# A change to a kernel

A Trainium2 kernel in raw Bass. Each change is traced through the code before it is run; then its result is given, and at the end why.

## The inputs

From the reference program:

~~~python
D_MODEL = 1024
BATCH = 1
SEQ = 256
DEPTH = 2
N_META = 16
Q_BLOCK = 128
ROPE_THETA = 500000.0
RMS_EPS = 1e-6
MLA_HEADS = 8
MLA_NOPE = 64
MLA_ROPE = 32
MLA_V = 64
MLA_Q_RANK = 384
MLA_KV_RANK = 256
DIFF_HEADS = 4
DIFF_DH = 64
DIFF_ROPE = DIFF_DH // 4
D_FF = -(-(8 * D_MODEL) // (3 * 256)) * 256
COL_Q_LAT = MLA_Q_RANK
COL_KV_LAT = MLA_KV_RANK
COL_K_ROPE = MLA_ROPE
COL_DIFF_Q = DIFF_HEADS * 2 * DIFF_DH
COL_DIFF_K = DIFF_HEADS * 2 * DIFF_DH
COL_DIFF_V = DIFF_HEADS * 2 * DIFF_DH
COL_GATE_A = D_MODEL
COL_GATE_B = D_MODEL
IN_COLS = COL_Q_LAT + COL_KV_LAT + COL_K_ROPE + COL_DIFF_Q + COL_DIFF_K + COL_DIFF_V + COL_GATE_A + COL_GATE_B
kernel_name = "hybrid_mla_diffattn_gated_block"
_drawn_inputs = setup_inputs
def setup_inputs(seed: int = 0) -> dict:
    key = jax.random.key(seed)
    ks = jax.random.split(key, 20)
    f32 = jnp.float32
    def w(k, shape, fan_in):
        return jax.random.normal(k, shape, f32) * (fan_in ** -0.5)
    def gain(k, shape):
        return 1.0 + 0.02 * jax.random.normal(k, shape, f32)
    return {
        "x": jax.random.normal(ks[0], (BATCH, SEQ, D_MODEL), f32),
        "meta_tokens": jax.random.normal(ks[1], (N_META, D_MODEL), f32),
        "norm_mix_pre": gain(ks[2], (DEPTH, D_MODEL)),
        "norm_mix_post": gain(ks[3], (DEPTH, D_MODEL)),
        "norm_ffn_pre": gain(ks[4], (DEPTH, D_MODEL)),
        "norm_ffn_post": gain(ks[5], (DEPTH, D_MODEL)),
        "w_in": w(ks[6], (DEPTH, D_MODEL, IN_COLS), D_MODEL),
        "mla_q_norm": gain(ks[7], (DEPTH, MLA_Q_RANK)),
        "mla_kv_norm": gain(ks[8], (DEPTH, MLA_KV_RANK)),
        "mla_w_uq": w(ks[9], (DEPTH, MLA_Q_RANK, MLA_HEADS * (MLA_NOPE + MLA_ROPE)), MLA_Q_RANK),
        "mla_w_ukv": w(ks[10], (DEPTH, MLA_KV_RANK, MLA_HEADS * (MLA_NOPE + MLA_V)), MLA_KV_RANK),
        "w_o_mla": w(ks[11], (DEPTH, MLA_HEADS * MLA_V, D_MODEL), MLA_HEADS * MLA_V),
        "diff_lambda": 0.1 * jax.random.normal(ks[12], (DEPTH, 4, DIFF_DH), f32),
        "diff_subln": gain(ks[13], (DEPTH, 2 * DIFF_DH)),
        "w_o_diff": w(ks[14], (DEPTH, DIFF_HEADS * 2 * DIFF_DH, D_MODEL), DIFF_HEADS * 2 * DIFF_DH),
        "w_out": w(ks[15], (DEPTH, D_MODEL, D_MODEL), D_MODEL),
        "w_gate_up": w(ks[16], (DEPTH, D_MODEL, 2 * D_FF), D_MODEL),
        "w_down": w(ks[17], (DEPTH, D_FF, D_MODEL), D_FF),
    }
def setup_inputs(seed=0):
    import zlib
    import numpy as np
    out = dict(_drawn_inputs(seed))
    spreads = {}
    factors = {'norm_ffn_post': 3.379,
     'mla_q_norm': 8.0,
     'mla_kv_norm': 7.302,
     'diff_lambda': 8.0,
     'diff_subln': 7.788}
    for name, (base, spread) in spreads.items():
        noise = np.random.default_rng([zlib.crc32(name.encode()), seed]).standard_normal(out[name].shape)
        drawn = base * np.exp(spread * noise) if base else spread * noise
        out[name] = __import__('jax').numpy.asarray(drawn.astype(out[name].dtype))
    for name, factor in factors.items():
        out[name] = (out[name] * factor).astype(out[name].dtype)
    return out
~~~

## The kernel

This version passes the check below. Parts that the changes do not touch are left out, as marked.

~~~python
import concourse.bass as bass
from concourse import mybir
from contextlib import ExitStack
import math
import numpy as np
P = 128
D_MODEL, SEQ, DEPTH, N_META = 1024, 256, 2, 16
TOK = SEQ + N_META
MLA_HEADS, NOPE, ROPE, MLA_V = 8, 64, 32, 64
Q_RANK, KV_RANK = 384, 256
DIFF_HEADS, DIFF_DH = 4, 64
DIFF_ROPE = DIFF_DH // 4
D_FF = -(-(8 * D_MODEL) // (3 * 256)) * 256
THETA, EPS = 500000.0, 1e-6
MLA_SCALE = 1.0 / math.sqrt(NOPE + ROPE)
DIFF_SCALE = 1.0 / math.sqrt(DIFF_DH)
LAM_INIT = [0.8 - 0.6 * math.exp(-0.3 * l) for l in range(DEPTH)]
MASKED = -1e30
KC = D_MODEL // P
QC, KVC = Q_RANK // P, KV_RANK // P
FC = D_FF // P
HW = NOPE + ROPE
DOWN_SPLIT = (6, 6, 5, 5)
SLOT = 8 * P
RING, RAW, AHEAD, BANKS = 8, 4, 6, 4
HI_AHEAD = AHEAD + 1
CH = [(0, 16), (16, 144), (144, 272)]
KEYS = [(0, 128), (128, 256), (256, 272)]
B0, B1, A0, A1 = 0, 272, 272, 416
HEAD_SUMS = 448
UNITS = DIFF_HEADS + MLA_HEADS
MAPS = 2 * DIFF_HEADS + MLA_HEADS
def first_map(u):
    return 2 * u if u < DIFF_HEADS else u + DIFF_HEADS
def token_chunks(t0):
    return [c for c in CH if c[0] >= t0]
NORMS = 7
PRE_MIX, NQ, NKV, NDIFF, POST_MIX, PRE_FFN, POST_FFN = range(NORMS)
PE_ADDS = {PRE_MIX, POST_MIX, PRE_FFN, POST_FFN}
LAST_NORM = NORMS * DEPTH - 1
CHUNKS = {PRE_MIX: KC, NQ: QC, NKV: KVC, POST_MIX: KC, PRE_FFN: KC, POST_FFN: KC}
ENDS = {"lat": [1] * 6, "dq": [1] * 4, "dk": [1] * 4, "dv": [1] * 4, "uq": [2, 2, 2], "ukv": [4, 4],
        "gate": [1] * 16, "oa": [2] * 4, "ob": [2] * 4, "out": [1] * 8, "gu": [1] * (2 * FC),
        "down": [0, 0, 0, 1] * KC}
TURNS = [("uq", 0), ("dv", 0), ("uq", 1), ("dv", 1), ("uq", 2), ("dv", 2), ("ukv", 0), ("dv", 3), ("ukv", 1)]
O_DQ = Q_RANK + KV_RANK + ROPE
O_DK = O_DQ + DIFF_HEADS * 2 * DIFF_DH
O_DV = O_DK + DIFF_HEADS * 2 * DIFF_DH
O_G = O_DV + DIFF_HEADS * 2 * DIFF_DH
G_MIXPRE, G_MIXPOST, G_FFNPRE, G_FFNPOST, G_Q, G_KV, G_SUB = 0, 8, 16, 24, 32, 35, 37
GAINS = 38
C_ID, C_MASK, C_MASKM, C_COSD, C_SIND, C_COSM, C_SINM = 0, 128, 256, 512, 784, 1056, 1328
C_ALL = 1600
class Plan:
    def __init__(self):
        self.slot, self.tile, self.name_of = {}, {}, []
        self.slot_done, self.tile_done = [], []
# ... lines 58 to 75 left out
        for l in range(DEPTH):
            for k in range(NORMS):
                if k in CHUNKS:
                    K = l * NORMS + k
# ... lines 80 to 87 left out
def build_trunk(nc: bass.Bass, xT, weights, gains, lam_in, consts, outT):
    f32, f32r, bf16 = mybir.dt.float32, mybir.dt.float32r, mybir.dt.bfloat16
    ALU, ACT, AX = mybir.AluOpType, mybir.ActivationFunctionType, mybir.AxisListType
    plan = Plan()
    ctx = ExitStack()
    with ctx:
        base = -(-nc.sbuf_base // 32) * 32
        def place(at, tensors):
            made = []
            for name, shape, dt in tensors:
                size = int(np.prod(shape[1:])) * (2 if dt == bf16 else 4)
                made.append(nc.alloc_sbuf_tensor_at(name, shape, dt, offset=at))
                at += -(-size // 32) * 32
            return made, at
# ... lines 102 to 115 left out
        (q_t, dqk, v_tok, gates), at = place(att0, [
            ("q_t", [P, MLA_HEADS, TOK], f32), ("dqk_t", [P, 8, TOK], f32),
            ("v_tok", [P, 3, 1024], f32), ("gates", [P, 16, TOK], f32)])
        gates_last_at = at - 4 * TOK
        k_t = nc.alloc_sbuf_tensor_at("k_t", [P, MLA_HEADS, TOK], f32, offset=base + 4 * (RAW + 2 * RING) * SLOT + 3 * 4 * KC * TOK)
        lat_at = at
        (lat_hi, lat_lo), at = place(lat_at, [("lat_hi", [P, QC + KVC, TOK], f32r), ("lat_lo", [P, QC + KVC, TOK], f32r)])
        (e_t, pt, pt_edge, ptm), _ = place(lat_at, [("e_t", [P, 2, 416], f32), ("pt", [P, 2, 384], f32), ("pt_edge", [16, 2, 32], f32),
                                                    ("ptm", [16, UNITS, 16], f32)])
        assert _ <= at
        v_at = at
        (kv_t, dv_t), at = place(v_at, [("kv_t", [P, MLA_HEADS, TOK], f32), ("dv_t", [P, DIFF_HEADS, TOK], f32)])
        (am_hi, am_lo, od), _ = place(v_at, [("am_hi", [P, 4, TOK], f32r), ("am_lo", [P, 4, TOK], f32r),
                                             ("od", [P, DIFF_HEADS, TOK], f32)])
        assert _ <= at
        (b_t,), at = place(at, [("b_t", [P, 4, TOK], f32)])
        (pm,), _ = place(lat_tmp_at, [("pm", [16, 3, 256], f32)])
        (maskmb,), _ = place(gates_last_at, [("maskmb", [16, 256], bf16)])
# ... lines 134 to 137 left out
        (od_hi, od_lo), _ = place(dqk_at, [("od_hi", [P, 4, TOK], f32r), ("od_lo", [P, 4, TOK], f32r)])
        (ff_hi, ff_lo, gbuf, ubuf, sbuf_, pbuf), _ = place(att0, [
            ("ff_hi", [P, FC, TOK], f32r), ("ff_lo", [P, FC, TOK], f32r), ("gbuf", [P, 2, TOK], f32),
            ("ubuf", [P, 2, TOK], f32), ("sbuf", [P, 2, TOK], f32), ("pbuf", [P, 2, TOK], f32)])
        assert _ <= nc.sbuf_usable_end
        ident = cst[:, 0:P]
# ... lines 144 to 150 left out
        rec = [small[:, 32 + 12 * i:44 + 12 * i] for i in range(2)]
# ... lines 152 to 159 left out
        ps = [ctx.enter_context(nc.psum_tensor(f"bank{i}", [P, 512], f32)) for i in range(8)]
        def sem(name):
            return ctx.enter_context(nc.semaphore(name))
# ... lines 163 to 168 left out
        pe_done, tile_free = sem("pe_done"), sem("tile_free")
# ... lines 170 to 172 left out
        norm_sum, norm_std, norm_rec, norm_bc, norm_ready = (sem(n) for n in ("norm_sum", "norm_std", "norm_rec", "norm_bc", "norm_ready"))
        r_ready, h_hi, h_lo = sem("r_ready"), sem("h_hi_ready"), sem("h_lo_ready")
        lat_ready_hi, lat_ready_lo = sem("lat_hi_ready"), sem("lat_lo_ready")
        rope_in, rope_done, kr_ready = sem("rope_in"), sem("rope_done"), sem("kr_ready")
        k_copied, q_placed = sem("k_copied"), sem("q_placed")
        v_ready, v_copied = sem("v_ready"), sem("v_copied")
        meta_half, meta_scores, meta_shift, meta_exp = (sem(n) for n in ("meta_half", "meta_scores", "meta_shift", "meta_exp"))
        meta_probs, meta_pt, meta_copied = sem("meta_probs"), sem("meta_pt"), sem("meta_copied")
        scores_ready, negmax_ready, exp_ready, probs_ready = (sem(n) for n in ("scores_ready", "negmax_ready", "exp_ready", "probs_ready"))
        pt_ready, pt_copied, pv_ready, out_hi, out_copied = (sem(n) for n in ("pt_ready", "pt_copied", "pv_ready", "out_hi", "out_copied"))
        od_squared, od_ready, od_hi_ready, od_lo_ready = sem("od_squared"), sem("od_ready"), sem("od_hi_ready"), sem("od_lo_ready")
        sig_ready, mix_ready, mix_hi, mix_lo = sem("sig_ready"), sem("mix_ready"), sem("mix_hi"), sem("mix_lo")
        silu_done, ff_prod, ff_hi_ready, ff_lo_ready = sem("silu_done"), sem("ff_prod"), sem("ff_hi_ready"), sem("ff_lo_ready")
        block = ctx.enter_context(nc.Block())
        def T0(l):
            return 0 if l < DEPTH - 1 else N_META
        def boundary_from(b):
            return N_META if b >= 2 * DEPTH - 1 else 0
        @block.sync
        def _(sp):
            def load(n, width, i=None, per=0):
                m = n if i is None else n + per * i
                if n >= RAW:
                    sp.wait_ge(lo_ready, m - RAW + 1)
                src = weights[bass.ds(m * P, P), 0:width] if i is not None else weights[m * P:(m + 1) * P, 0:width]
                sp.dma_start(w_raw[:, n % RAW, 0:width], src).then_inc(raw_in[n % RAW], 16)
# ... lines 199 to 233 left out
        def _(act):
            def split(n, i=None, per=0):
                if n >= plan.slots:
                    return
                u, v = (0, 0) if i is None else (per * i, 4 * per * i)
                act.wait_ge(raw_in[n % RAW], 16 * (n // RAW + (n % RAW >= 2)) + v)
                if n >= RING:
                    act.wait_ge(pe_done, plan.slot_done[n - RING] + u)
                act.activation(w_hi[:, n % RING, :], w_raw[:, n % RAW, :], ACT.Copy).then_inc(hi_ready, 1)
            def square(K, c, src, t0):
                if c == 0:
                    if K >= 2:
                        act.wait_ge(norm_sum, K - 1)
                    dst = acc[:, K % 2, t0:]
                else:
                    if plan.sq_free[K, c]:
                        how, value = plan.sq_free[K, c]
                        act.wait_ge(sq_added if how == "add" else norm_sum, value)
                    dst = sq[:, plan.sq_place[K, c], t0:]
                act.activation(dst, src, ACT.Square).then_inc(sq_ready, 1)
            def root(K, bank, width, t0, heads=1, col=0):
                act.wait_ge(norm_sum, K + 1)
                if K >= 2:
                    act.wait_ge(norm_rec, K - 1)
                n = heads * len(token_chunks(t0))
                act.activation(std[K % 2][:, 0:n], ps[bank][:, col:col + n], ACT.Sqrt, bias=eps, scale=1.0 / width).then_inc(norm_std, 1)
            def boundary(b, K, g, l):
                t0 = boundary_from(b)
                for c in range(KC):
                    act.wait_ge(r_ready, KC * (b - 1) + c + 1)
                    act.activation(hh[:, c, t0:], r[:, c, t0:], ACT.Copy, scale=gain[:, l, g + c:g + c + 1]).then_inc(h_hi, 1)
                    square(K, c, r[:, c, t0:], t0)
# ... lines 266 to 268 left out
            def first_hi(*chunks):
                for c in chunks:
                    act.wait_ge(x_in[c // 2], 16)
                    act.activation(hh[:, c, :], r[:, c, :], ACT.Copy, scale=gain[:, 0, G_MIXPRE + c:G_MIXPRE + c + 1]).then_inc(h_hi, 1)
            def quarter_split(q):
                act.wait_ge(half_in[q // 2], 16)
                cols = slice(q * SLOT // 4, (q + 1) * SLOT // 4)
                act.activation(w_hi[:, 0:2, cols], w_raw[:, 0:2, cols], ACT.Copy).then_inc(hi_ready if q == 3 else quarter_hi, 2 if q == 3 else 1)
            def first_squares(*chunks):
                for c in chunks:
                    square(0, c, r[:, c, :], 0)
# ... lines 280 to 293 left out
            for l in range(DEPTH):
                t0, K0 = T0(l), NORMS * l
                S = lambda name, i=0: plan.slot[l, name, i]
                TL = lambda name, i=0: plan.tile[l, name, i]
# ... lines 298 to 300 left out
                for i in range(6):
# ... lines 302 to 306 left out
                    if l and i == 0:
                        act.wait_ge(pt_ready, UNITS * l)
                    act.activation(lat_hi[:, i, c0:], lat[:, i % 2, c0:], ACT.Copy,
                                   scale=gain[:, l, G_Q + i:G_Q + i + 1]).then_inc(lat_ready_hi, 1)
# ... lines 311 to 320 left out
                root(K0 + NKV, 6, KV_RANK, 0)
                act.wait_ge(rope_done, 4 * l + 1)
                act.activation(k_t[64:96, :, :], krope[64:96, None, :].to_broadcast([32, MLA_HEADS, TOK]), ACT.Copy).then_inc(kr_ready, 1)
                for n in range(S("dq") + 4, S("dk") + 4):
                    split(n + HI_AHEAD)
                for st, i in TURNS:
                    split(S(st, i) + HI_AHEAD)
                    if (st, i) == ("dv", 2):
                        act.wait_ge(rope_done, 4 * (l + 1))
                        for q in range(4):
                            act.activation(q_t[64:96, q::4, t0:], q_rot[32 * q:32 * q + 32, :, t0:], ACT.Copy).then_inc(q_placed, 1)
                    if st == "ukv":
                        for h in range(4 * i, 4 * i + 4):
                            act.wait_ge(tile_free, TL("ukv", h) + 1)
                            act.activation(k_t[0:64, h, :], kv_t[0:64, h, :], ACT.Copy).then_inc(k_copied, 1)
                def v_evac(g):
                    act.wait_ge(v_ready, 3 * l + g + 1)
                    for c, (a, b) in enumerate(KEYS):
                        n = b - a
                        if g == 0:
                            act.activation(v_tok[0:n, c, 0:512], ps[4 + c][0:n, :], ACT.Copy).then_inc(v_copied, 1)
                        else:
                            act.activation(v_tok[0:n, c, 512 + 256 * (g - 1):768 + 256 * (g - 1)], ps[4 + c][0:n, 0:256], ACT.Copy).then_inc(v_copied, 1)
                def exps(u):
                    maps = [(4, 0, 0), (5, 1, 2)] if u < DIFF_HEADS else [(4 + u % 2, u % 2, 0)]
                    scale = DIFF_SCALE if u < DIFF_HEADS else MLA_SCALE
                    for m, (bank, e, s) in enumerate(maps):
                        act.wait_ge(negmax_ready, MAPS * l + first_map(u) + m + 1)
                        for part, (a, b) in enumerate(((B0, B1), (A0, A1))):
                            last = act.activation(e_t[:, e, a:b], ps[bank][:, a:b], ACT.Exp, bias=mx[u % 2][:, s + part:s + part + 1],
                                                  scale=scale, accum_out=sm[u % 2][:, s + part:s + part + 1])
                        last.then_inc(exp_ready, 1)
                def hi_out(u):
                    if u < DIFF_HEADS:
                        return
                    h = u - DIFF_HEADS
                    o = 64 * (h % 2)
                    act.wait_ge(pv_ready, UNITS * l + u + 1)
                    act.activation(am_hi[o:o + 64, h // 2, t0:], ps[7][o:o + 64, t0:TOK], ACT.Copy).then_inc(out_hi, 1)
                def pt_evac(u):
                    act.wait_ge(pt_ready, UNITS * l + u + 1)
                    b = u % 2
                    act.activation(pt_edge[:, b, :], ps[6][0:16, 384:416], ACT.Copy)
                    act.activation(pt[:, b, :], ps[6][:, 0:384], ACT.Copy).then_inc(pt_copied, 1)
                for i in range(16):
                    u = i - 4
                    if u < 0:
                        split(S("gate") + i + HI_AHEAD)
                        if i < 3:
                            v_evac(i)
# ... lines 371 to 375 left out
                    exps(u)
                    if u >= 1:
                        hi_out(u - 1)
                    split(S("gate") + i + HI_AHEAD)
                    if u == 0 and l == 0:
                        act.wait_ge(meta_pt, 1)
                        act.activation(ptm[:, :, :], ps[7][0:16, 256:256 + 16 * UNITS].rearrange("p (a b) -> p a b", a=UNITS), ACT.Copy).then_inc(meta_copied, 1)
                    if u == UNITS - 1:
                        act.activation(idle_act, eps, ACT.Sqrt)
                    pt_evac(u)
                    if u == 5:
                        act.wait_ge(out_copied, UNITS * l + 4)
                        act.activation(b_t[:, :, t0:], od[:, :, t0:], ACT.Square).then_inc(od_squared, 1)
                root(K0 + NDIFF, 6, 2 * DIFF_DH, t0, DIFF_HEADS, HEAD_SUMS)
# ... lines 390 to 395 left out
                for i in range(2, 4):
                    split(S("oa") + i + HI_AHEAD)
                    for d in range(2 * i - 4, 2 * i - 2):
                        act.wait_ge(od_ready, DIFF_HEADS * l + d + 1)
                        act.activation(od_hi[:, d, t0:], od[:, d, t0:], ACT.Copy, scale=gsub[:, l:l + 1]).then_inc(od_hi_ready, 1)
                def square_tile(K, t, m):
                    if m == KC - 2:
                        act.activation(idle_act, eps, ACT.Sqrt)
                    if m < KC - 1 and K != LAST_NORM:
                        act.wait_ge(tile_free, t + 1)
                        square(K, m, y[:, m, t0:], t0)
                    else:
                        act.wait_ge(pe_done, plan.tile_done[t])
                        square(K, m, ps[t % BANKS][:, t0:TOK], t0)
                def mix_split(m):
                    act.wait_ge(mix_ready, KC * l + m + 1)
                    act.activation(hh[:, m, t0:], gates[:, 8 + m, t0:], ACT.Copy).then_inc(mix_hi, 1)
                for i in range(4):
                    split(S("ob") + i + HI_AHEAD)
# ... lines 415 to 422 left out
                def pair(j, i=None, first=False):
# ... lines 424 to 427 left out
                    J = FC * l + j
# ... lines 429 to 436 left out
                def hi_ff(j, i=None):
                    p = 0 if i is None else 4 * i
                    act.wait_ge(ff_prod, FC * l + j + 1 + p)
                    dst = ff_hi[:, j, t0:] if i is None else ff_hi[:, bass.ds(4 * i + j, 1), t0:]
                    src = pbuf[:, j % 2, t0:] if i is None else pbuf[:, j % 2:j % 2 + 1, t0:]
                    act.activation(dst, src, ACT.Copy).then_inc(ff_hi_ready, 1)
                pair(0, first=True)
                pair(1)
# ... lines 445 to 448 left out
                TD, SD = TL("down"), S("down")
# ... lines 450 to 457 left out
        def _(pool):
            def sum_squares(K, t0):
                for c in range(1, CHUNKS[K % NORMS] - (K % NORMS in PE_ADDS)):
                    pool.wait_ge(sq_ready, plan.sq0[K] + c + 1)
                    if c > 1:
                        pool.wait_ge(sq_added, plan.add0[K] + c - 1)
                    pool.tensor_tensor(acc[:, K % 2, t0:], acc[:, K % 2, t0:], sq[:, plan.sq_place[K, c], t0:], ALU.add).then_inc(sq_added, 1)
            def rope_add(l, i, dst, src):
                if i == 0:
                    pool.wait_ge(sq_added, plan.add0[NORMS * l + NKV] + KVC - 1)
                else:
                    pool.wait_ge(rope_done, 4 * l + i)
                pool.wait_ge(rope_in, 4 * l + i + 1)
                pool.tensor_tensor(dst, dst, src, ALU.add).then_inc(rope_done, 1)
            sum_squares(0, 0)
            for l in range(DEPTH):
                t0, K0 = T0(l), NORMS * l
                sum_squares(K0 + NQ, t0)
                sum_squares(K0 + NKV, 0)
                rope_add(l, 0, krope[64:96, :], b_t[64:96, 0, :])
                rope_add(l, 1, dqk[:, 0:4, t0:], rot["dq"][:, :, t0:])
                rope_add(l, 2, dqk[:, 4:8, :], rot["dk"])
                rope_add(l, 3, q_rot[:, :, t0:], rot["uq"][:, :, t0:])
                pool.wait_ge(rope_done, 4 * (l + 1))
                for m in range(KC):
                    pool.wait_ge(tile_free, plan.tile[l, "ob", m] + 1)
                    pool.tensor_tensor(gates[:, 8 + m, t0:], gates[:, 8 + m, t0:], gates[:, m, t0:], ALU.add).then_inc(mix_ready, 1)
                sum_squares(K0 + POST_MIX, t0)
                sum_squares(K0 + PRE_FFN, t0)
                def product(j, i=None):
                    o = 0 if i is None else RING * i
                    p = 0 if i is None else 4 * i
                    J = FC * l + j
                    pool.wait_ge(silu_done, J + 1 + p)
                    pool.wait_ge(tile_free, plan.tile[l, "gu", 0] + 2 * j + 2 + o)
                    if J >= 2:
                        pool.wait_ge(ff_lo_ready, J - 1 + p)
                    pool.tensor_tensor(pbuf[:, j % 2, t0:], sbuf_[:, j % 2, t0:], ubuf[:, j % 2, t0:], ALU.mult).then_inc(ff_prod, 1)
                product(0)
                product(1)
# ... lines 498 to 504 left out
        def _(dve):
            steps = [0]
            def step(ins):
                steps[0] += 1
                ins.then_inc(dve_step, 1)
                return steps[0]
            def after(v):
                dve.wait_ge(dve_step, v)
            def split(n, i=None, per=0):
                if n >= plan.slots:
                    return
                u = 0 if i is None else per * i
                dve.wait_ge(hi_ready, n + 1 + u)
                dve.tensor_tensor(w_lo[:, n % RING, :], w_raw[:, n % RAW, :], w_hi[:, n % RING, :].bitcast(f32),
                                  ALU.subtract).then_inc(lo_ready, 1)
            def recip(K, t0, heads=1):
                n = heads * len(token_chunks(t0))
                dve.wait_ge(norm_std, K + 1)
                if K >= 2:
                    dve.wait_ge(norm_bc, K - 1)
                dve.reciprocal(rec[K % 2][:, 0:n], std[K % 2][:, 0:n]).then_inc(norm_rec, 1)
            def take(K, bank, dst, t0):
                dve.wait_ge(norm_bc, K + 1)
                dve.tensor_copy(dst[:, t0:], ps[bank][:, 64 + t0:64 + TOK]).then_inc(norm_ready, 1)
            def evac(t, dst, factor, rows=slice(0, P), t0=0):
                dve.wait_ge(pe_done, plan.tile_done[t])
                dve.tensor_tensor(dst, ps[t % BANKS][rows, t0:TOK], factor, ALU.mult).then_inc(tile_free, 1)
            def lo_part(b, c, g, l, t0):
                dve.wait_ge(h_hi, KC * b + c + 1)
                dve.scalar_tensor_tensor(out=hl[:, c, t0:], in0=r[:, c, t0:], scalar=gain[:, l, g + c:g + c + 1],
                                         in1=hh[:, c, t0:].bitcast(f32), op0=ALU.mult, op1=ALU.subtract).then_inc(h_lo, 1)
# ... lines 536 to 550 left out
            def nxt(b):
                return (G_FFNPRE, b // 2) if b % 2 else (G_MIXPRE, b // 2)
# ... lines 553 to 556 left out
            def quarter_split(q):
                dve.wait_ge(hi_ready if q == 3 else quarter_hi, 2 if q == 3 else q + 1)
                cols = slice(q * SLOT // 4, (q + 1) * SLOT // 4)
                dve.tensor_tensor(w_lo[:, 0:2, cols], w_raw[:, 0:2, cols], w_hi[:, 0:2, cols].bitcast(f32),
                                  ALU.subtract).then_inc(lo_ready if q == 3 else quarter_lo, 2 if q == 3 else 1)
# ... lines 562 to 572 left out
            def masks_and_lambda_sums():
                dve.wait_ge(id_in, 16)
                dve.wait_ge(mask_in, 32)
                dve.tensor_copy(identb[:, :], ident)
                dve.tensor_copy(maskb[:, :], stage[:, 0, 0:P])
                dve.tensor_copy(maskmb[:, 0:128], stage[0:16, 0, 128:256])
                dve.tensor_copy(maskmb[:, 128:256], stage[0:16, 1, 0:128]).then_inc(const_ready, 1)
                pairs = lam_raw.rearrange("p (a two d) -> p a two d", a=2 * DEPTH, two=2)
                prod = tres[:, 0:256].rearrange("p (a d) -> p a d", a=2 * DEPTH)
                after(step(dve.tensor_tensor(prod, pairs[:, :, 0, :], pairs[:, :, 1, :], ALU.mult)))
                dve.reduce_sum(lamp, prod, AX.X).then_inc(lam_ready, 1)
            def lambdas():
                dve.wait_ge(lam_exp, 1)
                for l in range(DEPTH):
                    v = step(dve.tensor_tensor(neglam[:, l:l + 1], lam_e[:, 2 * l + 1:2 * l + 2], lam_e[:, 2 * l:2 * l + 1], ALU.subtract))
                    after(v)
                    step(dve.tensor_scalar(neglam[:, l:l + 1], neglam[:, l:l + 1], LAM_INIT[l], None, ALU.subtract))
                    step(dve.tensor_scalar(gsub[:, l:l + 1], gain[:, l, G_SUB:G_SUB + 1], 1.0 - LAM_INIT[l], None, ALU.mult))
                after(steps[0])
                dve.memset(idle, 0.0).then_inc(const_ready, 1)
            for l in range(DEPTH):
                t0, K0 = T0(l), NORMS * l
                S = lambda name, i=0: plan.slot[l, name, i]
                TL = lambda name, i=0: plan.tile[l, name, i]
# ... lines 597 to 601 left out
                def rotary_factors():
                    for dst, tab in ((rc_d, cos_d), (rs_d, sin_d)):
                        step(dve.tensor_tensor(dst[:, :], rstd_h[:, :], tab, ALU.mult))
                    for dst, tab in ((rc_q, cos_m), (rs_q, sin_m)):
                        v = step(dve.tensor_tensor(dst[64:96, :], rstd_h[64:96, :], tab[64:96, :], ALU.mult))
                    after(v)
                for i in range(5):
                    c0 = t0 if i < QC else 0
                    if i >= 2 or l:
                        K = K0 + NQ if i < QC else K0 + NKV
# ... lines 612 to 685 left out
                def gate(i):
                    evac(TL("gate") + i, gates[:, i, t0:], rstd_h[:, t0:], t0=t0)
                def unit_maps(u):
                    return [(4, 0, 0), (5, 1, 2)] if u < DIFF_HEADS else [(4 + u % 2, u % 2, 0)]
                def negmax(u):
                    U = UNITS * l + u
                    if U >= 2:
                        dve.wait_ge(probs_ready, U - 1)
                    scale = DIFF_SCALE if u < DIFF_HEADS else MLA_SCALE
                    for m, (bank, e, s) in enumerate(unit_maps(u)):
                        dve.wait_ge(scores_ready, MAPS * l + first_map(u) + m + 1)
                        dve.reduce_max(mx[u % 2][:, s:s + 1], ps[bank][:, B0:B1], AX.X)
                        v = step(dve.reduce_max(mx[u % 2][:, s + 1:s + 2], ps[bank][:, A0:A1], AX.X))
                        after(v)
                        dve.tensor_scalar(mx[u % 2][:, s:s + 2], mx[u % 2][:, s:s + 2], -scale, None, ALU.mult).then_inc(negmax_ready, 1)
                def probs(u):
                    M = MAPS * l + first_map(u)
# ... lines 703 to 722 left out
                def out_part(u):
                    if u < DIFF_HEADS:
                        dve.wait_ge(pv_ready, UNITS * l + u + 1)
                        dve.tensor_copy(od[:, u, t0:], ps[7][:, t0:TOK]).then_inc(out_copied, 1)
                    else:
                        h = u - DIFF_HEADS
                        o = 64 * (h % 2)
                        dve.wait_ge(out_hi, MLA_HEADS * l + h + 1)
                        dve.tensor_tensor(am_lo[o:o + 64, h // 2, t0:], ps[7][o:o + 64, t0:TOK], am_hi[o:o + 64, h // 2, t0:].bitcast(f32),
                                          ALU.subtract).then_inc(out_copied, 1)
# ... lines 733 to 765 left out
                K = K0 + NDIFF
# ... lines 767 to 783 left out
                def mix_low(m):
                    dve.wait_ge(mix_hi, KC * l + m + 1)
                    dve.tensor_tensor(hl[:, m, t0:], gates[:, 8 + m, t0:], hh[:, m, t0:].bitcast(f32), ALU.subtract).then_inc(mix_lo, 1)
# ... lines 787 to 796 left out
                def to_y(K, t, m):
                    if m < KC - 1 and K != LAST_NORM:
                        dve.wait_ge(pe_done, plan.tile_done[t])
                    else:
                        dve.wait_ge(sq_ready, plan.sq0[K] + m + 1)
                    if K == LAST_NORM:
                        dve.tensor_scalar(y[:, m, t0:], ps[t % BANKS][:, t0:TOK], gain[:, l, G_FFNPOST + m:G_FFNPOST + m + 1], None,
                                          ALU.mult).then_inc(tile_free, 1)
                    else:
                        dve.tensor_copy(y[:, m, t0:], ps[t % BANKS][:, t0:TOK]).then_inc(tile_free, 1)
# ... lines 807 to 816 left out
                def pair(j, i=None, first=False):
# ... lines 818 to 820 left out
                    J = FC * l + j
# ... lines 822 to 832 left out
                def lo_ff(j, i=None):
                    p = 0 if i is None else 4 * i
                    dve.wait_ge(ff_hi_ready, FC * l + j + 1 + p)
                    at_j = slice(j, j + 1) if i is None else bass.ds(4 * i + j, 1)
                    dve.tensor_tensor(ff_lo[:, at_j, t0:], pbuf[:, j % 2:j % 2 + 1, t0:], ff_hi[:, at_j, t0:].bitcast(f32),
                                      ALU.subtract).then_inc(ff_lo_ready, 1)
# ... lines 839 to 857 left out
        def _(pe):
            def slot_ready(n, i=None):
                pe.wait_ge(lo_ready, n + 1 + (0 if i is None else RING * i))
            def bank_free(t, i=None, per=0):
                if t >= BANKS:
                    pe.wait_ge(tile_free, t - BANKS + 1 + (0 if i is None else per * i))
            def block(t, n, at, width, hi, lo, t0, first, last):
                dst = ps[t % BANKS][0:width, t0:TOK]
                wh, wl = (w[:, n % RING, at:at + width] for w in (w_hi, w_lo))
                pe.matmul(dst, wh, hi, start=first, stop=False)
                pe.matmul(dst, wh, lo, start=False, stop=False)
                return pe.matmul(dst, wl, hi, start=False, stop=last)
            def tile(t, n, at, width, src, t0, i=None, per=0, inside=None):
                bank_free(t, i, per)
                for k, (a, b) in enumerate(src):
                    if inside and k in inside:
                        inside[k]()
                    mm = block(t, n, at + k * width, width, a, b, t0, k == 0, k == len(src) - 1)
                mm.then_inc(pe_done, 1)
            def first_tiles(tiles, ready, before=None, spread_factors=None):
                if tiles[0][1]:
# ... lines 879 to 881 left out
                for k in range(KC):
# ... lines 883 to 892 left out
                    for t, n, src, t0 in tiles:
                        mm = pe.matmul(ps[t % BANKS][:, t0:TOK], w_hi[:, n % RING, k * P:(k + 1) * P], src[k][1],
                                       start=False, stop=k == KC - 1)
                        if k == KC - 1:
                            mm.then_inc(pe_done, 1)
            def sums(a, bank, col, srcs, count=True, last_ready=None):
                chunks = token_chunks(a)
                for s, src in enumerate(srcs):
                    if s:
                        last_ready()
                    for c, (t_a, _) in enumerate(chunks):
                        last = s == len(srcs) - 1 and c == len(chunks) - 1
                        mm = pe.matmul(ps[bank][:, col + c:col + c + 1], src[:, t_a:t_a + P], ones, start=s == 0 and c == 0, stop=last)
                if count:
                    mm.then_inc(norm_sum, 1)
            def norm_sums(K, bank, t0):
                k = K % NORMS
                pe.wait_ge(sq_added, plan.add0[K] + CHUNKS[k] - 1 - (k in PE_ADDS))
                before = K - 1 if k == NKV else K
                if before > 0:
                    pe.wait_ge(norm_ready, before)
                parts = [acc[:, K % 2, :]] + ([sq[:, plan.sq_place[K, CHUNKS[k] - 1], :]] if k in PE_ADDS else [])
                sums(t0, bank, 0, parts, last_ready=lambda: pe.wait_ge(sq_ready, plan.sq0[K] + CHUNKS[k]))
            def spread(K, bank, t0, col=0, count=True):
                for c, (a, b) in enumerate(token_chunks(t0)):
                    n = b - a
                    mm = pe.transpose(ps[bank][:, 64 + a:64 + b], rec[K % 2][0:n, col + c:col + c + 1].to_broadcast([n, P]), ident[0:n, 0:n])
                if count:
                    mm.then_inc(norm_bc, 1)
            def keep_clock(n):
                for _ in range(n):
                    pe.matmul(ps[6][:, 0:P], identb[:, :], identb[:, :], start=True, stop=True)
            def post_norm(K):
                norm_sums(K, 7, t0)
                keep_clock(10)
                norm_spread(K, 7, t0)
                keep_clock(28)
            def norm_spread(K, bank, t0):
                pe.wait_ge(norm_rec, K + 1)
                spread(K, bank, t0)
            pe.wait_ge(warm_ready, 1)
            keep_clock(50)
            for l in range(DEPTH):
                t0, K0 = T0(l), NORMS * l
                S = lambda name, i=0: plan.slot[l, name, i]
                TL = lambda name, i=0: plan.tile[l, name, i]
# ... lines 939 to 957 left out
                def latent_spreads():
                    norm_spread(K0 + NQ, 7, t0)
                    norm_spread(K0 + NKV, 6, 0)
# ... lines 961 to 980 left out
                            tile(TL("ukv", h), n, (h % 4) * KVC * P, P, kvsrc, 0)
                def v_transposes(g):
# ... lines 983 to 985 left out
                    else:
                        pe.wait_ge(tile_free, TL("ukv", 4 * g - 1) + 1)
                        pe.wait_ge(v_copied, 9 * l + 3 * g)
                    for c, (a, b) in enumerate(KEYS):
                        for s in range(4):
                            if g == 0:
                                mm = pe.transpose(ps[4 + c][0:b - a, s * P:(s + 1) * P], dv_t[:, s, a:b], ident)
                            else:
                                mm = pe.transpose(ps[4 + c][0:b - a, s * MLA_V:(s + 1) * MLA_V], kv_t[NOPE:, 4 * (g - 1) + s, a:b], ident[NOPE:, NOPE:])
                    mm.then_inc(v_ready, 1)
                def qk(u, a, b):
                    if u < DIFF_HEADS:
                        return [(dqk[o:o + 64, u, a:b], dqk[o:o + 64, 4 + u, :]) for o in (0, 64)]
                    h = u - DIFF_HEADS
                    return [(q_t[0:96, h, a:b], k_t[0:96, h, :])]
                def keys_ready():
                    pe.wait_ge(rope_done, 4 * (l + 1))
                    pe.wait_ge(q_placed, 4 * (l + 1))
                    pe.wait_ge(kr_ready, l + 1)
                    pe.wait_ge(k_copied, MLA_HEADS * (l + 1))
                def meta_rows():
                    pe.matmul(ps[7][0:16, 0:256], identb[0:16, 0:16], maskmb[:, :], start=True, stop=False)
                    maps = [(q, k) for u_ in range(4, 12) for q, k in qk(u_, 0, 16)]
                    maps += [qk(u_, 0, 16)[s] for s in range(2) for u_ in range(4)]
                    for m, (q, k) in enumerate(maps):
                        mm = pe.matmul(ps[7][0:16, 16 * m:16 * m + 16], q, k[:, 0:16], start=False, stop=m == 15)
                        if m == 11:
                            mm.then_inc(meta_half, 1)
                            pe.wait_ge(meta_half, 1)
                    mm.then_inc(meta_scores, 1)
                def meta_transposes():
                    pe.wait_ge(meta_probs, 1)
                    for u in range(UNITS):
                        m = 8 + u if u < DIFF_HEADS else u - DIFF_HEADS
                        mm = pe.matmul(ps[7][0:16, 256 + 16 * u:272 + 16 * u], pm[:, 2, 16 * m:16 * m + 16], ident[0:16, 0:16],
                                       start=True, stop=True)
                    mm.then_inc(meta_pt, 1)
                def scores(u):
                    U = UNITS * l + u
                    if U:
                        pe.wait_ge(exp_ready, MAPS * l + first_map(u))
                    for m, (q_a, k) in enumerate(qk(u, 16, 144)):
                        q_b = qk(u, 144, 272)[m][0]
                        bank = ps[4 + m] if u < DIFF_HEADS else ps[4 + u % 2]
                        pe.matmul(bank[:, B0:B1], q_b, k, start=True, stop=False)
                        pe.matmul(bank[:, A0:A1], q_a, k[:, 0:144], start=False, stop=False)
                        diagonals = bank[:, 144:432].rearrange("p (a b) -> p a b", a=2)[:, :, 0:P]
                        pe.matmul(diagonals, identb[:, :], maskb[:, None, :].to_broadcast([P, 2, P]), start=False, stop=True).then_inc(scores_ready, 1)
                def head_sums(d):
                    pe.wait_ge(od_squared, l + 1)
                    sums(t0, 6, HEAD_SUMS + len(token_chunks(t0)) * d, [b_t[:, d, :]], d == DIFF_HEADS - 1)
                def first_scores():
                    pe.wait_ge(v_copied, 9 * (l + 1))
                    scores(0)
                def transposes(u):
                    pe.wait_ge(probs_ready, UNITS * l + u + 1)
                    e = e_t[:, 0 if u < DIFF_HEADS else u % 2, :]
                    for col, src in ((0, A0), (128, B0), (256, B0 + 128)):
                        pe.transpose(ps[6][:, col:col + P], e[:, src:src + P], ident)
                    for col, src in ((384, A0 + 128), (400, B0 + 256)):
                        mm = pe.matmul(ps[6][0:16, col:col + 16], e[:, src:src + 16], ident[:, P - 16:P], start=True, stop=True)
                    mm.then_inc(pt_ready, 1)
                def pv(u):
                    U = UNITS * l + u
                    pe.wait_ge(pt_copied, U + 1)
                    if U:
                        pe.wait_ge(out_copied, U)
                    if u < DIFF_HEADS:
                        o, n, col = 0, P, P * u
                    else:
                        h = u - DIFF_HEADS
                        o, n, col = 64 * (h % 2), 64, 512 + 64 * h
                    b = u % 2
                    if l == 0:
                        pe.wait_ge(meta_copied, 1)
                        pe.matmul(ps[7][o:o + n, 0:16], v_tok[0:16, 0, col:col + n], ptm[:, u, :], start=True, stop=True)
                    pe.matmul(ps[7][o:o + n, 16:TOK], v_tok[:, 0, col:col + n], pt[:, b, 0:256], start=True, stop=False)
                    pe.matmul(ps[7][o:o + n, 144:TOK], v_tok[:, 1, col:col + n], pt[:, b, 256:384], start=False, stop=False)
                    pe.matmul(ps[7][o:o + n, 128:144], v_tok[0:16, 1, col:col + n], pt_edge[:, b, 0:16], start=False, stop=False)
                    pe.matmul(ps[7][o:o + n, 256:TOK], v_tok[0:16, 2, col:col + n], pt_edge[:, b, 16:32], start=False, stop=True).then_inc(pv_ready, 1)
                for i in range(16):
                    u = i - 4
                    inside = None
                    if u == -1:
                        inside = {4: first_scores}
                    elif u == 0 and l == 0:
# ... lines 1072 to 1088 left out
                K = K0 + NDIFF
                def two_half_tiles(st, src, chunk_ready):
                    slot_ready(S(st))
                    bank_free(TL(st) + 1)
                    for k in range(4):
                        chunk_ready(k)
                        for m in range(2):
                            mm = block(TL(st) + m, S(st), (m * 4 + k) * P, P, *src[k], t0, k == 0, k == 3)
                            if k == 3:
                                mm.then_inc(pe_done, 1)
                src = [(am_hi[:, k, t0:], am_lo[:, k, t0:]) for k in range(4)]
                def heads_ready(k):
                    if k == 1:
                        pv(UNITS - 1)
                    pe.wait_ge(out_copied, UNITS * l + DIFF_HEADS + 2 * (k + 1))
                two_half_tiles("oa", src, heads_ready)
                for m in range(2, KC):
# ... lines 1106 to 1149 left out
def rope_table(rot, rows, period):
    half = rot // 2
    inv = (np.float32(THETA) ** (-np.arange(0, rot, 2, dtype=np.float32) / np.float32(rot))).astype(np.float32)
    ang = (np.arange(TOK, dtype=np.float32)[:, None] * inv[None, :]).astype(np.float32)
    c, s = np.cos(ang).T.astype(np.float32), np.sin(ang).T.astype(np.float32)
    cos, sin = np.ones((P, TOK), np.float32), np.zeros((P, TOK), np.float32)
    for p0 in range(rows, P, period):
        cos[p0:p0 + half], cos[p0 + half:p0 + rot] = c, c
        sin[p0:p0 + half], sin[p0 + half:p0 + rot] = s, -s
    return cos, sin
def constants():
    c = np.zeros((P, C_ALL), np.float32)
    c[:, C_ID:C_ID + P] = np.eye(P)
    c[:, C_MASK:C_MASK + P] = np.where(np.arange(P)[None, :] > np.arange(P)[:, None], MASKED, 0.0)
    m16 = np.where(np.arange(16)[None, :] > np.arange(16)[:, None], MASKED, 0.0)
    for m in range(16):
        c[0:16, C_MASKM + 16 * m:C_MASKM + 16 * m + 16] = m16
    c[:, C_COSD:C_COSD + TOK], c[:, C_SIND:C_SIND + TOK] = rope_table(DIFF_ROPE, 0, DIFF_DH)
    c[:, C_COSM:C_COSM + TOK], c[:, C_SINM:C_SINM + TOK] = rope_table(ROPE, 0, ROPE)
    return c
def pack_weights(w_in, w_uq, w_ukv, w_oa, w_ob, w_out, w_gu, w_down):
    plan = Plan()
    packed = np.zeros((plan.slots, P, SLOT), np.float32)
    def blocks(w, k0, k1, c0, width):
        a = w[k0 * P:k1 * P, c0:c0 + width]
        return a.reshape(k1 - k0, P, width).transpose(1, 0, 2).reshape(P, (k1 - k0) * width)
    def put(n, parts):
        at = 0
        for a in parts:
            packed[n, :, at:at + a.shape[1]] = a
            at += a.shape[1]
    for l in range(DEPTH):
        S = lambda name, i=0: plan.slot[l, name, i]
# ... lines 1183 to 1211 left out
def kernel(x, meta_tokens, norm_mix_pre, norm_mix_post, norm_ffn_pre, norm_ffn_post, w_in, mla_q_norm,
# ... lines 1213 to 1215 left out
    A = lambda a: np.asarray(a)
# ... lines 1217 to 1227 left out
    ins = [nc.dram_tensor(k, v.shape, f32, kind="ExternalInput").ap() for k, v in arrays.items()]
    out = nc.dram_tensor("out_t", (P, KC * SEQ), f32, kind="ExternalOutput").ap()
# ... lines 1230 to 1234 left out
~~~

## The check

Each version is built for the chip and then run in the instruction-level simulator with its race detector on. The run must end, and the outputs must be finite and agree with the reference within bounds. A version can fail by a data race, a semaphore race, a deadlock, NaN or inf, wrong values, a read of memory that it has not written, or a refusal by the build. The simulator fills memory that was never written with NaN and refuses most reads of bytes that still belong to an earlier tile.

## Change 1, to the kernel above

~~~diff
--- before.py
+++ after.py
@@ -28,6 +28,9 @@
 KEYS = [(0, 128), (128, 256), (256, 272)]
 B0, B1, A0, A1 = 0, 272, 272, 416
 HEAD_SUMS = 448
+E_COLS = A0 + 2 * P
+T_A0, T_B0, T_A1, T_B1, T_B2 = 0, 128, 256, 272, 400
+PT_COLS = 416
 UNITS = DIFF_HEADS + MLA_HEADS
 MAPS = 2 * DIFF_HEADS + MLA_HEADS
 def first_map(u):
@@ -120,8 +123,7 @@
         k_t = nc.alloc_sbuf_tensor_at("k_t", [P, MLA_HEADS, TOK], f32, offset=base + 4 * (RAW + 2 * RING) * SLOT + 3 * 4 * KC * TOK)
         lat_at = at
         (lat_hi, lat_lo), at = place(lat_at, [("lat_hi", [P, QC + KVC, TOK], f32r), ("lat_lo", [P, QC + KVC, TOK], f32r)])
-        (e_t, pt, pt_edge, ptm), _ = place(lat_at, [("e_t", [P, 2, 416], f32), ("pt", [P, 2, 384], f32), ("pt_edge", [16, 2, 32], f32),
-                                                    ("ptm", [16, UNITS, 16], f32)])
+        (e_t, pt, ptm), _ = place(lat_at, [("e_t", [P, 2, E_COLS], f32), ("pt", [P, 2, PT_COLS], f32), ("ptm", [P, UNITS, 16], f32)])
         assert _ <= at
         v_at = at
         (kv_t, dv_t), at = place(v_at, [("kv_t", [P, MLA_HEADS, TOK], f32), ("dv_t", [P, DIFF_HEADS, TOK], f32)])
@@ -176,6 +178,7 @@
         rope_in, rope_done, kr_ready = sem("rope_in"), sem("rope_done"), sem("kr_ready")
         k_copied, q_placed = sem("k_copied"), sem("q_placed")
         v_ready, v_copied = sem("v_ready"), sem("v_copied")
+        v_padded, probs_padded = sem("v_padded"), sem("probs_padded")
         meta_half, meta_scores, meta_shift, meta_exp = (sem(n) for n in ("meta_half", "meta_scores", "meta_shift", "meta_exp"))
         meta_probs, meta_pt, meta_copied = sem("meta_probs"), sem("meta_pt"), sem("meta_copied")
         scores_ready, negmax_ready, exp_ready, probs_ready = (sem(n) for n in ("scores_ready", "negmax_ready", "exp_ready", "probs_ready"))
@@ -335,6 +338,8 @@
                             act.activation(k_t[0:64, h, :], kv_t[0:64, h, :], ACT.Copy).then_inc(k_copied, 1)
                 def v_evac(g):
                     act.wait_ge(v_ready, 3 * l + g + 1)
+                    if g == 0:
+                        act.wait_ge(v_padded, l + 1)
                     for c, (a, b) in enumerate(KEYS):
                         n = b - a
                         if g == 0:
@@ -360,8 +365,7 @@
                 def pt_evac(u):
                     act.wait_ge(pt_ready, UNITS * l + u + 1)
                     b = u % 2
-                    act.activation(pt_edge[:, b, :], ps[6][0:16, 384:416], ACT.Copy)
-                    act.activation(pt[:, b, :], ps[6][:, 0:384], ACT.Copy).then_inc(pt_copied, 1)
+                    act.activation(pt[:, b, :], ps[6][:, 0:PT_COLS], ACT.Copy).then_inc(pt_copied, 1)
                 for i in range(16):
                     u = i - 4
                     if u < 0:
@@ -379,7 +383,8 @@
                     split(S("gate") + i + HI_AHEAD)
                     if u == 0 and l == 0:
                         act.wait_ge(meta_pt, 1)
-                        act.activation(ptm[:, :, :], ps[7][0:16, 256:256 + 16 * UNITS].rearrange("p (a b) -> p a b", a=UNITS), ACT.Copy).then_inc(meta_copied, 1)
+                        act.wait_ge(probs_padded, 1)
+                        act.activation(ptm[0:16, :, :], ps[7][0:16, 256:256 + 16 * UNITS].rearrange("p (a b) -> p a b", a=UNITS), ACT.Copy).then_inc(meta_copied, 1)
                     if u == UNITS - 1:
                         act.activation(idle_act, eps, ACT.Sqrt)
                     pt_evac(u)
@@ -475,10 +480,17 @@
                 sum_squares(K0 + NQ, t0)
                 sum_squares(K0 + NKV, 0)
                 rope_add(l, 0, krope[64:96, :], b_t[64:96, 0, :])
+                pool.wait_ge(rope_done, 4 * l + 1)
+                pool.memset(v_tok[:, 2, :], 0.0).then_inc(v_padded, 1)
+                pool.wait_ge(v_padded, l + 1)
                 rope_add(l, 1, dqk[:, 0:4, t0:], rot["dq"][:, :, t0:])
                 rope_add(l, 2, dqk[:, 4:8, :], rot["dk"])
                 rope_add(l, 3, q_rot[:, :, t0:], rot["uq"][:, :, t0:])
                 pool.wait_ge(rope_done, 4 * (l + 1))
+                pool.wait_ge(pe_done, plan.tile_done[plan.tile[l, "ukv", MLA_HEADS - 1]])
+                if l == 0:
+                    pool.memset(ptm[:, :, :], 0.0)
+                pool.memset(e_t[:, :, A1:E_COLS], 0.0).then_inc(probs_padded, 1)
                 for m in range(KC):
                     pool.wait_ge(tile_free, plan.tile[l, "ob", m] + 1)
                     pool.tensor_tensor(gates[:, 8 + m, t0:], gates[:, 8 + m, t0:], gates[:, m, t0:], ALU.add).then_inc(mix_ready, 1)
@@ -914,9 +926,8 @@
                 parts = [acc[:, K % 2, :]] + ([sq[:, plan.sq_place[K, CHUNKS[k] - 1], :]] if k in PE_ADDS else [])
                 sums(t0, bank, 0, parts, last_ready=lambda: pe.wait_ge(sq_ready, plan.sq0[K] + CHUNKS[k]))
             def spread(K, bank, t0, col=0, count=True):
-                for c, (a, b) in enumerate(token_chunks(t0)):
-                    n = b - a
-                    mm = pe.transpose(ps[bank][:, 64 + a:64 + b], rec[K % 2][0:n, col + c:col + c + 1].to_broadcast([n, P]), ident[0:n, 0:n])
+                for c, (a, _) in enumerate(token_chunks(t0)):
+                    mm = pe.transpose(ps[bank][:, 64 + a:64 + a + P], rec[K % 2][:, col + c:col + c + 1].to_broadcast([P, P]), ident)
                 if count:
                     mm.then_inc(norm_bc, 1)
             def keep_clock(n):
@@ -1024,11 +1035,12 @@
                     U = UNITS * l + u
                     if U:
                         pe.wait_ge(exp_ready, MAPS * l + first_map(u))
-                    for m, (q_a, k) in enumerate(qk(u, 16, 144)):
-                        q_b = qk(u, 144, 272)[m][0]
-                        bank = ps[4 + m] if u < DIFF_HEADS else ps[4 + u % 2]
+                    banks = (ps[4], ps[5]) if u < DIFF_HEADS else (ps[4 + u % 2],)
+                    for bank, (q_b, k) in zip(banks, qk(u, 144, 272)):
                         pe.matmul(bank[:, B0:B1], q_b, k, start=True, stop=False)
+                    for bank, (q_a, k) in zip(banks, qk(u, 16, 144)):
                         pe.matmul(bank[:, A0:A1], q_a, k[:, 0:144], start=False, stop=False)
+                    for bank in banks:
                         diagonals = bank[:, 144:432].rearrange("p (a b) -> p a b", a=2)[:, :, 0:P]
                         pe.matmul(diagonals, identb[:, :], maskb[:, None, :].to_broadcast([P, 2, P]), start=False, stop=True).then_inc(scores_ready, 1)
                 def head_sums(d):
@@ -1039,30 +1051,26 @@
                     scores(0)
                 def transposes(u):
                     pe.wait_ge(probs_ready, UNITS * l + u + 1)
+                    if u == 0:
+                        pe.wait_ge(probs_padded, l + 1)
                     e = e_t[:, 0 if u < DIFF_HEADS else u % 2, :]
-                    for col, src in ((0, A0), (128, B0), (256, B0 + 128)):
-                        pe.transpose(ps[6][:, col:col + P], e[:, src:src + P], ident)
-                    for col, src in ((384, A0 + 128), (400, B0 + 256)):
-                        mm = pe.matmul(ps[6][0:16, col:col + 16], e[:, src:src + 16], ident[:, P - 16:P], start=True, stop=True)
+                    for end, src in ((T_A1 + 16, A0 + P), (T_B2 + 16, B0 + 2 * P), (T_A0 + P, A0), (T_B0 + P, B0), (T_B1 + P, B0 + P)):
+                        mm = pe.transpose(ps[6][:, end - P:end], e[:, src:src + P], ident)
                     mm.then_inc(pt_ready, 1)
                 def pv(u):
                     U = UNITS * l + u
                     pe.wait_ge(pt_copied, U + 1)
                     if U:
                         pe.wait_ge(out_copied, U)
-                    if u < DIFF_HEADS:
-                        o, n, col = 0, P, P * u
-                    else:
-                        h = u - DIFF_HEADS
-                        o, n, col = 64 * (h % 2), 64, 512 + 64 * h
-                    b = u % 2
+                    col = P * u if u < DIFF_HEADS else P * (DIFF_HEADS + (u - DIFF_HEADS) // 2)
+                    v = [v_tok[:, c, col:col + P] for c in range(3)]
+                    p = pt[:, u % 2, :]
                     if l == 0:
                         pe.wait_ge(meta_copied, 1)
-                        pe.matmul(ps[7][o:o + n, 0:16], v_tok[0:16, 0, col:col + n], ptm[:, u, :], start=True, stop=True)
-                    pe.matmul(ps[7][o:o + n, 16:TOK], v_tok[:, 0, col:col + n], pt[:, b, 0:256], start=True, stop=False)
-                    pe.matmul(ps[7][o:o + n, 144:TOK], v_tok[:, 1, col:col + n], pt[:, b, 256:384], start=False, stop=False)
-                    pe.matmul(ps[7][o:o + n, 128:144], v_tok[0:16, 1, col:col + n], pt_edge[:, b, 0:16], start=False, stop=False)
-                    pe.matmul(ps[7][o:o + n, 256:TOK], v_tok[0:16, 2, col:col + n], pt_edge[:, b, 16:32], start=False, stop=True).then_inc(pv_ready, 1)
+                        pe.matmul(ps[7][:, 0:16], v[0], ptm[:, u, :], start=True, stop=True)
+                    pe.matmul(ps[7][:, 16:TOK], v[0], p[:, T_A0:T_A1], start=True, stop=False)
+                    pe.matmul(ps[7][:, 128:TOK], v[1], p[:, T_A1:T_B2], start=False, stop=False)
+                    pe.matmul(ps[7][:, 256:TOK], v[2], p[:, T_B2:PT_COLS], start=False, stop=True).then_inc(pv_ready, 1)
                 for i in range(16):
                     u = i - 4
                     inside = None
~~~

### Trace

1. The diff, hunk by hunk.
- Constants: `E_COLS` = 272+256 = 528; `T_A0, T_B0, T_A1, T_B1, T_B2` = 0, 128, 256, 272, 400; `PT_COLS` = 416.
- Placement: `e_t` [P,2,528], `pt` [P,2,416], `ptm` [P,12,16]; `pt_edge` goes away.
- New semaphores `v_padded` and `probs_padded`.
- ACT: `v_evac(0)` waits on `v_padded`; `pt_evac` becomes one copy of 416 columns of bank 6; the `ptm` copy waits on `probs_padded` and writes rows 0:16.
- Pool: a memset of `v_tok[:, 2, :]`, a wait on `pe_done`, and memsets of `ptm` (layer 0) and `e_t[:, :, 416:528]`.
- PE: `spread` uses whole 128-row transposes; `scores` is reordered over banks 4 and 5; `transposes` makes five full transposes into bank 6; `pv` uses full 128-row operands and all rows of bank 7.

2. Placement. `e_t` takes 2·528·4 = 4224 bytes, `pt` 3328, `ptm` 768: 8320 in all. `lat_hi` and `lat_lo` take 5·272·4 = 5440 each, 10880 together, so `assert _ <= at` holds and the footprint does not grow. `e_t` lies at 0..4224, `pt` at 4224..7552, `ptm` at 7552..8320, all over the latents.

3. `v_tok` padding. Pool runs `rope_add(l, 0, ...)`, waits `rope_done >= 4l+1`, then issues `pool.memset(v_tok[:, 2, :], 0.0).then_inc(v_padded, 1)`. Does ACT write rows 0:16 of chunk 2 before the zeros? `act.wait_ge(v_padded, l + 1)` at g = 0 stands before all three groups, and ACT is strict FIFO; values are 1 and 2 for the two layers. Does PE see rows 16..127? `first_scores` waits `v_copied >= 9(l+1)`, whose increments follow ACT's wait. Ordered.

4. Does the layer 1 memset collide with `ff_hi`/`ff_lo`, which share `att0`, or with layer 0's `pv`? `rope_add(1, 0)` waits `rope_in >= 5`, which DVE gives for layer 1's rotary key. That value comes from a latent tile in PSUM, after all of layer 0's down matmuls, and the Trainium skill's TensorE page says that matmuls complete in program order. The earlier readers are finished. At layer 0 the placements of `rot`, `stage` and `q_rot` are left out, so an alias with chunk 2 of `v_tok` cannot be examined.

5. `e_t` and `ptm` padding. Pool waits `pe_done >= plan.tile_done[plan.tile[l, "ukv", 7]]`. `TURNS` ends with `("ukv", 1)`, tiles 4..7, after all three `uq` entries, so tile 7 is the last reader of the latents. Key 7 is also used by ACT's `TL("ukv", h)`. The memset of columns 416..527 is disjoint from ACT's `Exp` writes to 0..415.
The readers: `transposes(0)` waits `probs_padded >= l+1`, and later units follow in PE order. ACT waits `probs_padded >= 1` before its `ptm` copy. Only the second memset carries the increment. Can the `ptm` memset still be running then? On the skill's GPSIMD page a core starts instruction N+1 only when its own share of N is finished, and completion needs all eight cores, so the increment covers both. Layer 1's latent writes over the pads come after `pt_ready >= 12`, hence after `probs_padded`.

6. Could the new Pool waits form a cycle? ACT's wait on `rope_done >= 4(l+1)` is met before Pool reaches the `pe_done` wait. `v_padded` is incremented after `rope_add` 0 alone. The `ukv` tiles need latents, weight slots and `tile_free`, none of them given by the Pool instructions behind the wait. `mix_ready` comes later. No cycle.

7. `transposes`, in order of (columns, source): 144:272 from e 400:528; 288:416 from e 256:384; 0:128 from 272:400; 128:256 from 0:128; 272:400 from 128:256. What survives: 0:128 is A with keys 0..127; 128:256 is B with keys 0..127; 256:272 is A's queries 112..127 with keys 128..143 on rows 0..15; 272:400 is B with keys 128..255; 400:416 is B's queries 112..127 with keys 256..271 on rows 0..15. The removed matmuls with `ident[:, P - 16:P]` selected exactly those queries.
Does an overlapping transpose add instead of overwrite? `v_transposes` writes banks 4..6 at g = 0 over 0:512, then at g = 1 over 0:256, and only transposes are printed there; correct values for g = 1 require overwriting. Writes land in PE order.

8. Rows 16..127 of the two edge blocks. In 256:272 they are e 416..527, zero by the memset, and multiply `v_tok` chunk 1, whose rows are all real. In 400:416 they are A's probabilities for keys 0..111, finite, and multiply `v_tok[:, 2]`, zero there. Both contribute 0, with no NaN source. The `probs` body is left out; its scale factors are per part, as `sm` has one column for each of A and B.

9. `pv`. v0 × p[0:256] goes to 16:272 (256 columns); v1 × p[256:400] to 128:272 (144 columns: 16 for tokens 128..143, 128 for 144..271); v2 × p[400:416] to 256:272. Widths and tokens agree. The first has `start=True` and covers every column that the later two add to. In layer 0 the meta matmul writes 0:16 earlier; the next `start` clears bits, not its data. `ptm` rows 16..127 are zero, so v0's other rows add nothing.
For MLA, u = 4 (h = 0) gives col 512, u = 5 also 512, u = 11 (h = 7) gives 128·7 = 896. Head h lies at 512+64h, so its result is on rows 64·(h%2), where `hi_out` and `out_part` read. Can the now full-row write clobber the other half while it is read? `pe.wait_ge(out_copied, U)` demands that every earlier unit has been copied; DVE's copy itself follows `out_hi`. Closed.

10. Buffer reuse in bank 6 and `pt`. The next transposes need probabilities for u+1, which need ACT's exps(u+1), issued after `pt_evac(u)`. Thus the wider read 0:416 is finished. `HEAD_SUMS` at 448 lies outside.

11. `scores`. Units 0..3: B into banks 4 and 5, then A into both, then the two diagonals. Within each bank the order stays start, plain, diagonal. Row groups 0 and 64 write separate banks. `scores_ready` still rises for map 0, then map 1. MLA has one bank and `zip` takes one pair. `diagonals` covers 144:272 and 288:416 as before.

12. `spread`. Does `rec` hold valid values on rows 16..127 in the meta column? `sums` uses `src[:, t_a:t_a + P]`, so column c = 0 holds sums for tokens 0..127; `root` and `recip` write all 128 rows. With t0 = 0: columns 64:192, then 80:208, then 208:336. The later ones overwrite, leaving tokens 0..15 at 64:80 and the rest exact. With t0 = 16 only the last two run, as before. The extent stays inside 64:336. Operands are [128,128] fp32 with the full identity, legal; the increment remains on the last transpose. For NDIFF layer 0 the columns reach 11 of 12, all written.

13. Legality: Pool's memsets touch SBUF only; `pt_evac` reads PSUM on ACT with 416 columns inside one bank.

14. No printed line gives a failure. The riskiest access is the full-row read of `e_t` columns 416..527 and `v_tok` chunk 2, closed by `pe.wait_ge(probs_padded, l + 1)` and `act.wait_ge(v_padded, l + 1)`. What remains is unseen aliasing of `v_tok` at layer 0 and the unseen slices of `probs`. The forecast is a pass.

Verdict before the run: it passes the check (chance of passing: 85 in 100).

### Result

The version passed the check. It also gave the right result on a Trainium2 chip.

## Why change 1 passed

A near version failed with a data race:

~~~text
RaceCondition: Serialization hazard (Pool instruction with Q7 core 0 writing SBUF partitions 64-79 then Pool instruction with Q7 core 4 writing SBUF partitions 64-79): the earlier instruction is Pool instruction #15 and engine Pool is only synchronized with Pool instructions through #14 when the current instruction issues; two Q7 cores both reading, or both writing, the same 16 SBUF partitions at the same time can corrupt data and hang the Pool engine (seen on trn2 hardware). Make the Pool engine wait for the earlier instruction's completion before it issues the current one.
Earlier instruction:
[cut]
~~~

From that version to this one:

~~~diff
--- before.py
+++ after.py
@@ -481,5 +481,7 @@
                 sum_squares(K0 + NKV, 0)
                 rope_add(l, 0, krope[64:96, :], b_t[64:96, 0, :])
+                pool.wait_ge(rope_done, 4 * l + 1)
                 pool.memset(v_tok[:, 2, :], 0.0).then_inc(v_padded, 1)
+                pool.wait_ge(v_padded, l + 1)
                 rope_add(l, 1, dqk[:, 0:4, t0:], rot["dq"][:, :, t0:])
                 rope_add(l, 2, dqk[:, 4:8, :], rot["dk"])
~~~

The place that could most easily break is Pool's queue around the new memset. `rope_add(l, 0, krope[64:96, :], ...)` starts at partition 64, so its Q7 cores are counted from there and core 0 serves partitions 64-79. `pool.memset(v_tok[:, 2, :], 0.0)` starts at partition 0, so core 4 serves partitions 64-79. Without a wait, two cores may write the same 16 partitions at once. The bytes differ; the message's rule concerns the partitions.

The near version lacks `pool.wait_ge(rope_done, 4 * l + 1)` and `pool.wait_ge(v_padded, l + 1)`. Its message names core 0 writing 64-79, then core 4 writing 64-79, synchronized only through #14. The rotary add is the only printed Pool instruction that starts at partition 64, so it is the earlier one, and the memset comes next. The first wait orders that pair, since `rope_add` 0 increments `rope_done` to 4l+1.

The second wait makes Pool wait for the memset before later instructions; whether any pair needs it is not run. Before the change, `pool.wait_ge(rope_done, 4 * l + i)` in `rope_add(l, 1, ...)` stood straight after the partition-64 add and protected it. The rule comes from the message and the settled core count; the GPSIMD page adds that consecutive Pool instructions are no barrier between cores.

The trace in hindsight. The forecast was right, but no step tested the hazard that the near version shows. Step 3 quotes the memset after the `rope_done` wait, yet closes only the ACT and PE order; the core overlap at partitions 64-79 and the wait on `v_padded` go unweighed. Step 14 ranks the full-row reads as riskiest; the near run puts the break on Pool's own queue. Step 6 treats the waits only as a possible cycle.

No printed line makes a step false, but one claim rests on left-out lines. In step 5, "`transposes(0)` waits `probs_padded >= l+1`, and later units follow in PE order" is sound, but "Layer 1's latent writes over the pads come after `pt_ready >= 12`" has its wait printed only for ACT's `lat_hi`; the writes of `lat_lo`, which `ptm` overlies, are left out.

Steps 4, 8 and 14 rest partly on left-out lines. The pass settles their aliasing and `probs` doubts for the simulator, and the chip gave the right result.

To carry over. When a change inserts a Pool instruction beside one whose operand starts at another partition, count each one's Q7 cores from its own start partition and require a Pool wait on the earlier one's completion where different cores meet the same 16 partitions.
